# A change to a kernel

A Trainium2 kernel in Tile for eight cores. Each change is traced through the code before it is run; then its result is given, and at the end why.

## The inputs

From the reference program:

~~~python
D_MODEL = 1024
BATCH = 1
SEQ = 1024
DEPTH = 2
N_A_LAYERS = DEPTH // 2
N_B_LAYERS = DEPTH - N_A_LAYERS
MLSTM_HEADS = 8
MLSTM_QK_DIM = D_MODEL // 2 // MLSTM_HEADS
MLSTM_V_DIM = D_MODEL // MLSTM_HEADS
MLSTM_CHUNK = 64
MLSTM_SPLITS = [MLSTM_HEADS * MLSTM_QK_DIM, MLSTM_HEADS * MLSTM_QK_DIM, MLSTM_HEADS * MLSTM_V_DIM,
                MLSTM_HEADS * MLSTM_V_DIM, MLSTM_HEADS, MLSTM_HEADS]
MLSTM_IN = sum(MLSTM_SPLITS)
FOX_HEADS = 16
FOX_HEAD_DIM = D_MODEL // FOX_HEADS
FOX_BLOCK = 128
D_FF = 2816
CONV_WIDTH = 3
EPS = 1e-6
kernel_name = 'hybrid_mlstm_fox_yoco_trunk'
_drawn_inputs = setup_float32
def setup_float32(seed: int = 0) -> dict:
    key = jax.random.key(0)
    ks = jax.random.split(key, 24)
    D, H = D_MODEL, MLSTM_HEADS
    f32 = jnp.float32
    def nrm(k, shape, scale):
        return jax.random.normal(k, shape, f32) * scale
    def gain(k, shape):
        return 1.0 + 0.05 * jax.random.normal(k, shape, f32)
    x = jax.random.normal(ks[0], (BATCH, SEQ, D), f32)
    norm_mix_pre = gain(ks[1], (DEPTH, D))
    norm_mix_post = gain(ks[2], (DEPTH, D))
    norm_ffn_pre = gain(ks[3], (DEPTH, D))
    norm_ffn_post = gain(ks[4], (DEPTH, D))
    mlstm_w_in = nrm(ks[5], (N_A_LAYERS, D, MLSTM_IN), D ** -0.5)
    mlstm_b_gate = jnp.concatenate([
        nrm(ks[6], (N_A_LAYERS, H), 0.1),
        jax.random.uniform(ks[7], (N_A_LAYERS, H), f32, minval=3.0, maxval=6.0)], axis=-1)
    mlstm_norm = gain(ks[8], (N_A_LAYERS, H * MLSTM_V_DIM))
    mlstm_w_out = nrm(ks[9], (N_A_LAYERS, H * MLSTM_V_DIM, D), (H * MLSTM_V_DIM) ** -0.5)
    kv_norm = gain(ks[10], (D,))
    kv_w = nrm(ks[11], (D, 2 * D + FOX_HEADS), D ** -0.5)
    kv_b_f = jax.random.uniform(ks[12], (FOX_HEADS,), f32, minval=1.0, maxval=6.0)
    fox_w_qg = nrm(ks[13], (N_B_LAYERS, D, 2 * D), D ** -0.5)
    fox_w_out = nrm(ks[14], (N_B_LAYERS, D, D), D ** -0.5)
    ffn_w_up = nrm(ks[15], (DEPTH, D, 2 * D_FF), D ** -0.5)
    ffn_conv_w = nrm(ks[16], (DEPTH, CONV_WIDTH, 2 * D_FF), CONV_WIDTH ** -0.5)
    ffn_conv_b = nrm(ks[17], (DEPTH, 2 * D_FF), 0.02)
    ffn_w_down = nrm(ks[18], (DEPTH, D_FF, D), D_FF ** -0.5)
    return {'x': x, 'norm_mix_pre': norm_mix_pre, 'norm_mix_post': norm_mix_post,
            'norm_ffn_pre': norm_ffn_pre, 'norm_ffn_post': norm_ffn_post,
            'mlstm_w_in': mlstm_w_in, 'mlstm_b_gate': mlstm_b_gate, 'mlstm_norm': mlstm_norm,
            'mlstm_w_out': mlstm_w_out, 'kv_norm': kv_norm, 'kv_w': kv_w, 'kv_b_f': kv_b_f,
            'fox_w_qg': fox_w_qg, 'fox_w_out': fox_w_out, 'ffn_w_up': ffn_w_up,
            'ffn_conv_w': ffn_conv_w, 'ffn_conv_b': ffn_conv_b, 'ffn_w_down': ffn_w_down}
def setup_float32(seed=0):
    import zlib
    import numpy as np
    out = dict(_drawn_inputs(seed))
    spreads = {}
    factors = {}
    for name, (base, spread) in spreads.items():
        noise = np.random.default_rng([zlib.crc32(name.encode()), seed]).standard_normal(out[name].shape)
        drawn = base * np.exp(spread * noise) if base else spread * noise
        out[name] = __import__('jax').numpy.asarray(drawn.astype(out[name].dtype))
    for name, factor in factors.items():
        out[name] = (out[name] * factor).astype(out[name].dtype)
    return out
def setup_inputs():
    return {k: jnp.asarray(v).astype(jnp.bfloat16) for k, v in setup_float32(0).items()}
~~~

## The kernel

This version passes the check below. Parts that the changes do not touch are left out, as marked.

~~~python
from contextlib import ExitStack
from concourse import bass, mybir
F32 = mybir.dt.float32
BF = mybir.dt.bfloat16
ACT = mybir.ActivationFunctionType
ALU = mybir.AluOpType
AX = mybir.AxisListType
G8 = [list(range(8))]
EPS = 1e-6
D = 1024
NEG = -1.0e30
SEGS = ((0, 512), (512, 384), (896, 128))
NCH = 11
def input_shard_spec():
    c8 = ("core_a", "core_b", "hbm")
    return {"x": (None, c8, None), "mlstm_norm": (None, c8)}
def kernel(tc, ins, outs):
    nc = tc.nc
    pid = nc.partition_id()
    V, A, P, T, Y = nc.vector, nc.scalar, nc.gpsimd, nc.tensor, nc.sync
    sync_dep = mybir.DependencyInfo(mybir.DependencyClass.Sync, mybir.DependencyReason.DATA)
    with ExitStack() as es:
        cst = es.enter_context(tc.sbuf_pool(name="cst", bufs=1))
# ... lines 24 to 27 left out
        tmp = es.enter_context(tc.sbuf_pool(name="tmp", bufs=2))
        sml = es.enter_context(tc.sbuf_pool(name="sml", bufs=2))
# ... lines 30 to 32 left out
        def mm_tile(name):
            return mmp.tile([128, 1024], F32, name=name, tag="mm")
        def tp_tile(shape, dt, name):
            return tpp.tile(shape, dt, name=name, tag="tp")
        def rtile(shape, dt, name, off):
            return reg.tile(shape, dt, name=name, tag=name, offset=off)
        def r2tile(shape, dt, name, off):
            return rg2.tile(shape, dt, name=name, tag=name, offset=off)
        def after(inst, *deps):
            for d in deps:
                if d is not None:
                    tc.add_manual_dep(inst.ins, d.ins.name, sync_dep, reason="dma_gate")
            return inst
        A.preload_act_table_set("natural_log_exp_and_others")
        x_sb = cst.tile([128, D], BF, name="x_sb")
        Y.dma_start(out=x_sb[:], in_=ins["x"][0])
        nrow = cst.tile([40, 128], BF, name="nrow")
        A.dma_start(out=nrow[0:16, :], in_=ins["norm_mix_pre"].rearrange("l (k p) -> (l k) p", p=128))
        win = wts.tile([128, 8, 386], BF, name="win", tag="wqk")
# ... lines 52 to 59 left out
        bgb = cst.tile([128, 16], BF, name="bgb")
        Y.dma_start(out=bgb[:], in_=ins["mlstm_b_gate"][0:1, :].partition_broadcast(128))
        mnw = cst.tile([128, 128], BF, name="mnw")
        Y.dma_start(out=mnw[:], in_=ins["mlstm_norm"][0:1, :].partition_broadcast(128))
        ones = cst.tile([128, 128], F32, name="ones")
        V.memset(ones[:], 1.0)
        idf = cst.tile([128, 128], F32, name="idf")
        P.affine_select(idf[:], ones[:], pattern=[[-1, 128]], compare_op=ALU.is_equal, fill=0.0, base=0, channel_multiplier=1)
        idb = cst.tile([128, 128], BF, name="idb")
        V.tensor_copy(idb[:], idf[:])
        mhalf = cst.tile([128, 8], F32, name="mhalf")
        V.memset(mhalf[:], -0.5)
        def rstd(src, name):
            r = sml.tile([128, src.shape[-1]], F32, name=name)
            P.tensor_tensor(r[:], src, mhalf[:, 0 : src.shape[-1]], ALU.pow)
            return r
        def diag(r, name, r2=None):
            d = tmp.tile([128, 128], BF, name=name, tag=name)
            if r2 is None:
                V.tensor_scalar(d[:], idb[:], r, None, ALU.mult)
            else:
                V.tensor_scalar(d[:], idb[:], r, r2, ALU.mult, ALU.mult)
            return d
        def junk():
            return tmp.tile([128, 1024], BF, name="jk", tag="jk", bufs=1)
        def warm(n):
            w = tp_tile([128, 512], F32, "warm")
            for _ in range(n):
                T.matmul(w[:], idb[:], x_sb[:, 0:512], start=True, stop=True)
        def stats(proj, wb, name, xres=None):
            st = sml.tile([128, 3, 4], F32, name="st")
            V.memset(st[:, :, 3:4], 0.0)
            V.memset(st[:, 0, 3:4], EPS)
            yw = act.tile([128, D], BF, name=name + "yw", tag="yw")
            for q, (c, n) in enumerate(SEGS):
                sl = slice(c, c + n)
                y = proj(q)
                ys = tmp.tile([128, 512], BF, name="ys", tag="ys", bufs=1)
                A.copy(ys[:, 0:n], y)
                j = junk()
                A.activation(j[:, 0:n], y, ACT.Square, scale=1.0 / 32, accum_out=st[:, 0, q : q + 1])
                V.tensor_tensor(yw[:, sl], ys[:, 0:n], wb[:, sl], ALU.mult)
                if xres is None:
                    continue
                j = junk()
                A.activation(j[:, 0:n], yw[:, sl], ACT.Square, scale=1.0 / 32, accum_out=st[:, 1, q : q + 1])
                j = tmp.tile([128, 512], BF, name="jv", tag="jv", bufs=1)
                V.tensor_tensor_reduce(j[:, 0:n], yw[:, sl], xres[:, sl], 2.0 / D, 0.0, ALU.mult, ALU.add, st[:, 2, q : q + 1])
            sm = sml.tile([128, 3], F32, name="sm")
            k = 3 if xres is not None else 1
            V.tensor_reduce(sm[:, 0:k], st[:, 0:k, :], AX.X, ALU.add)
            return yw, sm
        def turned(xb, dB, yw=None, dA=None):
            hps = [tp_tile([128, 4, 128], F32, "hps") for _ in range(2)]
            for kt in range(8):
                sl = slice(kt * 128, kt * 128 + 128)
                o = hps[kt // 4][:, kt % 4, :]
                T.matmul(o, xb[:, sl], dB[:], start=True, stop=yw is None)
                if yw is not None:
                    T.matmul(o, yw[:, sl], dA[:], start=False, stop=True)
            return hps
        def post(proj, xres, xb, s0, wb, name):
            yw, sm = stats(proj, wb, name, xres)
            warm(12)
            r = rstd(sm[:, 0:1], "r1")
            u = sml.tile([128, 1], F32, name="u")
            V.scalar_tensor_tensor(u[:], sm[:, 1:2], r[:], sm[:, 2:3], ALU.mult, ALU.add)
            s1 = sml.tile([128, 1], F32, name="s1")
            V.scalar_tensor_tensor(s1[:], u[:], r[:], s0, ALU.mult, ALU.add)
            t1 = sml.tile([128, 1], F32, name="t1")
            V.tensor_scalar(t1[:], s1[:], 0.0, EPS, ALU.max, ALU.add)
            r2 = rstd(t1[:], "r2")
            dB = diag(r2[:], "dB")
            dA = diag(r[:], "dA", r2[:])
            return r, yw, s1, turned(xb, dB, yw, dA)
        def update(r, yw, xres, name):
            x1 = xres if name != "a" else act.tile([128, D], F32, name=name + "x", tag="xr")
            x1b = act.tile([128, D], BF, name=name + "xb", tag="xb")
            V.scalar_tensor_tensor(x1[:], yw[:], r[:], xres[:], ALU.mult, ALU.add)
            A.copy(x1b[:], x1[:])
            return x1, x1b
        def gather(hps, wcol):
            halls = [rtile([128, 8, 256], BF, f"hall{p}", p * 4096) for p in range(4)]
            srcs = [r2tile([128, 256], BF, f"hs{p}", 512 * p) for p in range(4)]
            if wcol is None:
                for p in range(2):
                    A.copy(srcs[p][:], hps[0][:, 2 * p : 2 * p + 2, :])
                    V.tensor_copy(srcs[2 + p][:], hps[1][:, 2 * p : 2 * p + 2, :])
            else:
                for p in range(2):
                    for q in range(2):
                        kt = 2 * p + q
                        A.activation(
                            srcs[p][:, q * 128 : q * 128 + 128], hps[0][:, kt, :], ACT.Copy, scale=ncol[:, wcol + kt : wcol + kt + 1]
                        )
                    V.tensor_tensor(
                        srcs[2 + p][:].rearrange("p (k t) -> p k t", k=2),
                        hps[1][:, 2 * p : 2 * p + 2, :],
                        ncol[:, wcol + 4 + 2 * p : wcol + 6 + 2 * p].unsqueeze(2).broadcast_to([128, 2, 128]),
                        ALU.mult,
                    )
            with tc.collective(replica_groups=G8, shared_outs=[h[:] for h in halls], sems=4) as cc:
                incs = []
                for p in range(4):
                    incs.append(
                        cc.remote_dma_broadcast_einops(halls[p][:], srcs[p][:], remote_sem=cc.sems[p], repeat="R p f -> S p R f")
                    )
                for p in range(4):
                    cc.wait_inc(cc.sems[p], incs[p], acquire=[halls[p][:]])
            return halls
        def hrhs(halls, kt, hf):
            o = (kt % 2) * 128
            return halls[kt // 2][:, 4 * hf : 4 * hf + 4, o : o + 128]
        def hlhs(halls, kt, r):
            o = (kt % 2) * 128
            return halls[kt // 2][:, r, o : o + 128]
        def a2a(dst, src):
            with tc.collective(replica_groups=G8, shared_outs=[dst], sems=1) as cc:
                n = cc.remote_dma_broadcast_einops(dst, src, remote_sem=cc.sems[0], rearrange="R p S f -> S p R f")
                cc.wait_inc(cc.sems[0], n, acquire=[dst])
        def out_proj(mixA, wo, then=None):
            def seg(q):
                c, n = SEGS[q]
                y = mm_tile("yo")
                for r in range(8):
                    m = T.matmul(y[:, 0:n], mixA[:, r, :], wo[:, r, c : c + n], start=r == 0, stop=r == 7)
                if q == 0 and then:
                    then(m)
                return y[:, 0:n]
            return seg
        def log_sigmoid(z, n, name):
            az = sml.tile([128, n], F32, name=name + "az")
            V.scalar_tensor_tensor(az[:], z, -1.0, z, ALU.mult, ALU.min)
            e = sml.tile([128, n], F32, name=name + "e")
            A.activation(e[:], az[:], ACT.Exp)
            A.activation(e[:], e[:], ACT.Ln, bias=ones[:, 0:1])
            lf = sml.tile([128, n], F32, name=name + "lf")
            V.scalar_tensor_tensor(lf[:], z, 0.0, e[:], ALU.min, ALU.subtract)
            return lf
        def cumsum(lf, nh, name):
            n = nh * 8
            cs = tp_tile([128, 2 * n], F32, name + "cs")
            T.matmul(cs[:, 0:n], utri[:], lf, start=True, stop=True)
            T.matmul(cs[:, n : 2 * n], ones[:], lf, start=True, stop=True)
            inc = sml.tile([128, nh, 9], F32, name=name + "inc")
            V.memset(inc[:, :, 0:1], 0.0)
            for h in range(nh):
                V.tensor_tensor_scan(inc[:, h, 1:9], ones[:, 0:8], cs[:, n + 8 * h : n + 8 * h + 8], 0.0, ALU.mult, ALU.add)
            F = sml.tile([128, nh, 8], F32, name=name + "F")
            V.tensor_tensor(F[:], cs[:, 0:n].rearrange("p (h b) -> p h b", b=8), inc[:, :, 0:8], ALU.add)
            return F
        def split3(src, dst, name):
            cur = src
            for k in range(3):
                V.tensor_copy(dst(k), cur)
                if k < 2:
                    nx = sml.tile(list(src.shape), F32, name=f"{name}r{k}")
                    V.tensor_tensor(nx[:], cur, dst(k), ALU.subtract)
                    cur = nx[:]
        PAIRS = {0: ((0, 1), (2, 3)), 1: ((0, 1), (2, 3), (4, 5), (6, 7))}
        def piece(i, hf):
            t0 = max(128 * i, 512 * hf)
            return t0, 512 * hf + 512 - t0
        j = junk()
        ss = sml.tile([128, 2], F32, name="ss")
        A.activation(j[:, 0:512], x_sb[:, 0:512], ACT.Square, scale=1.0 / 32, accum_out=ss[:, 0:1])
        jv = tmp.tile([128, 512], BF, name="jv", tag="jv", bufs=1)
        V.tensor_tensor_reduce(jv[:], x_sb[:, 512:1024], x_sb[:, 512:1024], 1.0 / D, 0.0, ALU.mult, ALU.add, ss[:, 1:2])
        t0e = sml.tile([128, 1], F32, name="t1")
        V.tensor_scalar(t0e[:], ss[:, 0:1], ss[:, 1:2], EPS, ALU.add, ALU.add)
        r0 = rstd(t0e[:], "r2")
        s0 = cst.tile([128, 1], F32, name="s0")
        V.tensor_add(s0[:], ss[:, 0:1], ss[:, 1:2])
        tpn = tp_tile([128, 40], BF, "tpn")
        T.transpose(tpn[:, 0:16], nrow[0:16, :], idb[:16, :16])
        ncol = cst.tile([128, 40], F32, name="ncol")
# ... lines 236 to 238 left out
        hps = turned(x_sb, dB)
        H = gather(hps, 0)
        warm(8)
        utri = cst.tile([128, 128], F32, name="utri")
        P.affine_select(utri[:], ones[:], pattern=[[1, 128]], compare_op=ALU.is_ge, fill=0.0, base=0, channel_multiplier=-1)
        mkp = cst.tile([128, 128], F32, name="mkp")
        V.tensor_scalar(mkp[:], utri[:], NEG, -NEG, ALU.mult, ALU.add)
        mktb = cst.tile([128, 128], BF, name="mktb")
        V.tensor_scalar(mktb[:], mkp[:], -1.0, None, ALU.mult)
        mkrb = cst.tile([128, 128], BF, name="mkrb")
# ... lines 249 to 251 left out
        sel24 = cst.tile([24, 8, 128], BF, name="sel24")
# ... lines 253 to 267 left out
        after(Y.dma_start(out=win[:, :, 128:256], in_=w_in[:, :, bass.ds(pid * 128 + 2048, 128)]), first_mm)
        wo = [wts.tile([128, 8, D], BF, name="wo0", tag="wo")]
        def load_wo(t, src, *dep):
            sv = src.rearrange("(r p) d -> p r d", p=128)
            for q in range(4):
                after(Y.dma_start(out=t[:, 2 * q : 2 * q + 2, :], in_=sv[:, 2 * q : 2 * q + 2, :]), *dep)
        def load_up(l, c, *dep):
            w = wts.tile([128, 8, 512], BF, name=f"wup{l}_{c}", tag=f"wup{c}")
            src = ins["ffn_w_up"][l].rearrange("(k p) c -> p k c", p=128)
            for gv in range(2):
                c0 = gv * 2816 + c * 256
                after(Y.dma_start(out=w[:, :, gv * 256 : gv * 256 + 256], in_=src[:, :, c0 : c0 + 256]), *dep)
            return w
        def load_down(l, c, *dep):
            w = rtile([128, 2, D], BF, f"wdn{l}_{c}", c * 4096)
            src = ins["ffn_w_down"][l].rearrange("(f p) d -> p f d", p=128)
            after(Y.dma_start(out=w[:], in_=src[:, 2 * c : 2 * c + 2, :]), *dep)
            return w
        wpost = []
        def load_wpost(nm, l, *dep):
            t = cst.tile([128, D], BF, name=f"{nm}{l}", tag="wpost", bufs=2)
            after(Y.dma_start(out=t[:], in_=ins[nm][l : l + 1, :].partition_broadcast(128)), *dep)
            wpost.append(t)
        load_wpost("norm_mix_post", 0)
        load_wo(wo[0], ins["mlstm_w_out"][0])
        wup = [[load_up(0, 0)]]
        cwr = act.tile([44, 2, 4, 128], BF, name="cwr", tag="yw")
        for l in range(2):
            Y.dma_start(out=cwr[:, l, 0:3, :], in_=ins["ffn_conv_w"][l].rearrange("j (t p) -> t j p", p=128))
            Y.dma_start(out=cwr[:, l, 3, :], in_=ins["ffn_conv_b"][l].rearrange("(t p) -> t p", p=128))
        bfx = cst.tile([128, 2], BF, name="bfx")
        Y.dma_start(out=bfx[:], in_=ins["kv_b_f"].rearrange("(o c) -> o c", o=1)[:, bass.ds(pid * 2, 2)].partition_broadcast(128))
        load_wpost("norm_ffn_post", 0)
        wup[0] += [load_up(0, 1)]
        wkq = wts.tile([128, 8, 514], BF, name="wkq", tag="wqk")
        kvw = ins["kv_w"].rearrange("(k p) c -> p k c", p=128)
        qgw = ins["fox_w_qg"][0].rearrange("(k p) c -> p k c", p=128)
        Y.dma_start(out=wkq[:, :, 0:128], in_=kvw[:, :, bass.ds(pid * 128, 128)])
        Y.dma_start(out=wkq[:, :, 128:256], in_=kvw[:, :, bass.ds(pid * 128 + 1024, 128)])
        Y.dma_start(out=wkq[:, :, 256:258], in_=kvw[:, :, bass.ds(pid * 2 + 2048, 2)])
        Y.dma_start(out=wkq[:, :, 258:386], in_=qgw[:, :, bass.ds(pid * 128 + 1024, 128)])
        Y.dma_start(out=wkq[:, :, 386:514], in_=qgw[:, :, bass.ds(pid * 128, 128)])
        wup[0] += [load_up(0, c) for c in range(2, 5)]
        mnh = cst.tile([128, 128], F32, name="mnh")
        sgw = r2tile([128, 8, 128], BF, "sgw", 6208)
        def o_proj(ops, rs):
            for r in rs:
                for kt in range(8):
                    T.matmul(ops[:, r % 4 * 128 : r % 4 * 128 + 128], hlhs(H, kt, r), win[:, kt, 128:256], start=kt == 0, stop=kt == 7)
        vaug = r2tile([128, 8, 130], BF, "vaug", 4096)
        V.memset(vaug[:, :, 128:129], 1.0)
        bgf = cst.tile([128, 2], F32, name="bgf")
        V.tensor_copy(bgf[:, 0:1], bgb[:, bass.ds(pid, 1)])
        V.tensor_copy(bgf[:, 1:2], bgb[:, bass.ds(pid + 8, 1)])
        gz = act.tile([128, 8, 2], F32, name="gz")
        for rg in range(2):
# ... lines 324 to 330 left out
        for rg in range(2):
            pv = vps[rg][:].rearrange("p (r c) -> p r c", c=256)
            A.copy(vaug[:, rg * 4 : rg * 4 + 4, 0:128], pv[:, :, 0:128])
        qT = rtile([64, D], BF, "qT", 24576)
        kT = rtile([64, D], BF, "kT", 26624)
        V.tensor_scalar(qT[:, 0:512], qk[0:64, 0:512], 0.125, None, ALU.mult)
        Ff = cumsum(lf[:], 1, "lm")
        o_proj(opa, (2, 3))
        ac = act.tile([128, 8], F32, name="ac")
        V.tensor_sub(ac[:], gz[:, :, 0], Ff[:, 0, :])
        a3 = sml.tile([128, 24], BF, name="a3")
        split3(ac[:], lambda k: a3[:, 8 * k : 8 * k + 8], "sa")
        atp = tp_tile([24, 128], BF, "atp")
        T.transpose(atp[:], a3[:], idb[:])
        opb = mm_tile("opb")
        o_proj(opb, (4, 5, 6, 7))
        aT = sml.tile([24, 128], BF, name="aT")
        V.tensor_copy(aT[:], atp[:])
        abc = mm_tile("abc")
        for b in range(8):
            T.matmul(abc[:, b * 128 : b * 128 + 128], sel24[:, b, :], aT[:], start=True, stop=True)
        Mb = rtile([128, D], F32, "Mb", 16384)
        for hf in range(2):
            sl = slice(hf * 512, hf * 512 + 512)
            V.tensor_tensor_scan(
                Mb[:, sl], ones[:, 0:1].broadcast_to([128, 512]), abc[:, sl], 0.0 if hf == 0 else Mb[:, 511:512], ALU.mult, ALU.max
            )
        A.copy(kT[:, 0:512], qk[64:128, 0:512])
        A.activation(qT[:, 512:1024], qk[0:64, 512:1024], ACT.Copy, scale=0.125)
        A.copy(kT[:, 512:1024], qk[64:128, 512:1024])
        th = junk()
        A.activation(th[:, 0:512], opa[:], ACT.Tanh, scale=0.5)
        A.activation(th[:, 512:1024], opb[:, 0:512], ACT.Tanh, scale=0.5)
        hsT = r2tile([128, 8, 128], BF, "hsT", 0)
        hsA = r2tile([128, 8, 128], BF, "hsA", 2048)
        where = [{}, {}]
        enm = act.tile([128, 8], F32, name="enm")
        def st_unit(hf, pi):
            ps = mm_tile("stp")
            dx = rtile([128, D], BF, f"dx{pi % 2}", 28672 + 2048 * (pi % 2))
            pt = rtile([128, D], BF, f"pt{hf}{pi}", 32768 + 2048 * (2 * hf + pi))
            o = 0
            for i in PAIRS[hf][pi]:
                t0, w = piece(i, hf)
                T.matmul(ps[:, o : o + w], kT[:, 128 * i : 128 * i + 128], qT[:, t0 : t0 + w], start=True, stop=True)
                A.activation(dx[:, o : o + w], Mb[:, t0 : t0 + w], ACT.Exp, bias=ac[:, i : i + 1], scale=-1.0)
                if 128 * i >= 512 * hf:
                    dd = dx[:, o : o + 128]
                    P.affine_select(dd, dd, pattern=[[1, 128]], compare_op=ALU.is_ge, fill=0.0, base=0, channel_multiplier=-1)
                where[hf][i] = (pt, o, t0)
                o += w
            V.tensor_tensor(pt[:, 0:o], ps[:, 0:o], dx[:, 0:o], ALU.mult)
        def exp_neg_m():
            mcp = tp_tile([128, 8], F32, "mcp")
            for b in range(8):
                T.matmul(mcp[:, b : b + 1], Mb[:, b * 128 : b * 128 + 128], idf[:, 0:1], start=True, stop=True)
            mt = sml.tile([128, 8], F32, name="mt")
            V.tensor_tensor(mt[:], Ff[:, 0, :], mcp[:], ALU.add)
            A.activation(enm[:], mt[:], ACT.Exp, scale=-1.0)
        def num(hf):
            nps = mm_tile("nps")
            for jj in range(4):
                jb = 4 * hf + jj
                for i in range(jb + 1):
                    pt, o, t0 = where[hf][i]
                    c = o + 128 * jb - t0
                    T.matmul(nps[:, jj * 256 : jj * 256 + 129], pt[:, c : c + 128], vaug[:, i, 0:129], start=i == 0, stop=i == jb)
            return nps
        def head_norm(hf, nps):
            nv = nps[:].rearrange("p (j c) -> p j c", c=256)
            ss4 = sml.tile([128, 4], F32, name="ss4")
            den = sml.tile([128, 4], F32, name="den")
            A.activation(den[:], nv[:, :, 128], ACT.Abs)
            for jj in range(4):
                j = junk()
                A.activation(j[:, 0:128], nv[:, jj, 0:128], ACT.Square, accum_out=ss4[:, jj : jj + 1])
            V.tensor_tensor(den[:], den[:], enm[:, 4 * hf : 4 * hf + 4], ALU.max)
            V.scalar_tensor_tensor(den[:], den[:], EPS, den[:], ALU.mult, ALU.mult)
            V.scalar_tensor_tensor(den[:], ss4[:], 1.0 / 128, den[:], ALU.mult, ALU.add)
            return rstd(den[:], "r4")
        def head_out(hf, nps, ff):
            nv = nps[:].rearrange("p (j c) -> p j c", c=256)
            hs = tmp.tile([128, 4, 128], BF, name="hs", tag="ho")
            tpt = tp_tile([128, 512], BF, "hst")
            for jj in range(4):
                V.scalar_tensor_tensor(hs[:, jj, :], nv[:, jj, 0:128], ff[:, jj : jj + 1], sgw[:, 4 * hf + jj, :], ALU.mult, ALU.mult)
            for jj in range(4):
                T.transpose(tpt[:, jj * 128 : jj * 128 + 128], hs[:, jj, :], idb[:])
            for g in range(2):
                A.copy(hsT[:, 4 * hf + 2 * g : 4 * hf + 2 * g + 2, :], tpt[:, g * 256 : g * 256 + 256].rearrange("p (j c) -> p j c", c=128))
        st_unit(0, 0)
        st_unit(0, 1)
        V.tensor_scalar(mnh[:], mnw[:], 0.5, None, ALU.mult)
        V.scalar_tensor_tensor(
            sgw[:], th[:].rearrange("p (r c) -> p r c", c=128), 1.0, mnh[:].unsqueeze(1).broadcast_to([128, 8, 128]), ALU.add, ALU.mult
        )
        st_unit(1, 0)
        exp_neg_m()
        n0 = num(0)
        st_unit(1, 1)
        st_unit(1, 2)
        st_unit(1, 3)
        f0 = head_norm(0, n0)
        n1 = num(1)
        f1 = head_norm(1, n1)
        head_out(0, n0, f0)
        head_out(1, n1, f1)
        A.preload_act_table_set("gelu_apprx_tanh_and_others")
        a2a(hsA[:], hsT[:])
        tpn = tp_tile([128, 40], BF, "tpn")
        T.transpose(tpn[:], nrow[:], idb[:40, :40])
        V.tensor_copy(ncol[:, 16:40], tpn[:, 16:40])
        cw = []
        for l in range(2):
            c = cst.tile([128, 4, 44], F32, name=f"cw{l}")
            cwp = tp_tile([128, 4, 44], BF, "cwp")
            for g in range(4):
                T.transpose(cwp[:, g, :], cwr[:, l, g, :], idb[:44, :44])
            V.tensor_copy(c[:], cwp[:])
            cw.append(c)
        for kt in range(8):
            V.tensor_scalar(wkq[:, kt, 0:258], wkq[:, kt, 0:258], ncol[:, 32 + kt : 33 + kt], None, ALU.mult)
            V.tensor_scalar(wkq[:, kt, 258:514], wkq[:, kt, 258:514], ncol[:, 8 + kt : 9 + kt], None, ALU.mult)
        hal = act.tile([128, 9, 16], BF, name="hal")
        V.memset(hal[:, 0:1, :], 0.0)
        def ffn(hps, l, wcol, name, mid, upd):
            hb = act.tile([128, 8, 2], BF, name=name + "hb", tag="hb")
            for g in range(2):
                V.tensor_tensor(
                    hb[:, 4 * g : 4 * g + 4, :],
                    hps[g][:, :, 126:128],
                    ncol[:, wcol + 4 * g : wcol + 4 * g + 4].unsqueeze(2).broadcast_to([128, 4, 2]),
                    ALU.mult,
                )
            with tc.collective(replica_groups=G8, shared_outs=[hal[:, 1:9, :]], sems=1) as cc:
                n = cc.remote_dma_broadcast_einops(
                    hal[:, 1:9, :], hb[:].rearrange("p k t -> p (k t)"), remote_sem=cc.sems[0], repeat="R p f -> S p R f"
                )
                cc.wait_inc(cc.sems[0], n, acquire=[hal[:, 1:9, :]])
            hT = r2tile([128, 8, 130], BF, name + "hT", 5632)
            V.tensor_tensor(
                hT[:, 4:8, 2:130], hps[1][:], ncol[:, wcol + 4 : wcol + 8].unsqueeze(2).broadcast_to([128, 4, 128]), ALU.mult
            )
            for kt in range(4):
                A.activation(hT[:, kt, 2:130], hps[0][:, kt, :], ACT.Copy, scale=ncol[:, wcol + kt : wcol + kt + 1])
            res = upd()
            halo = V.tensor_copy(hT[:, :, 0:2], hal[:, bass.ds(pid, 1), :].rearrange("p o (k t) -> p (o k) t", t=2))
            mid(halo)
            gall = r2tile([128, 22, 128], BF, name + "g", 0)
            def gate(c, ys):
                gl = tmp.tile([128, 2, 128], F32, name="gl", tag="gl")
                A.activation(gl[:], ys[0][:], ACT.Gelu_apprx_tanh)
                (V if c == NCH - 1 else P).tensor_tensor(gall[:, 2 * c : 2 * c + 2, :], gl[:], ys[1][:], ALU.mult)
            prev = None
            for c in range(NCH):
                u = mm_tile("up")
                w = wup[l][c]
                for gv in range(2):
                    for q in range(2):
# ... lines 490 to 494 left out
                ys = [tmp.tile([128, 2, 128], F32, name=f"cy{gv}", tag=f"cy{gv}") for gv in range(2)]
                for gv in range(2):
                    y = ys[gv]
                    us = tmp.tile([128, 2, 130], F32, name=f"us{gv}", tag=f"us{gv}")
# ... lines 499 to 519 left out
            def seg(q):
                c, n = SEGS[q]
                y2 = mm_tile("ydn")
                for f in range(22):
                    T.matmul(y2[:, 0:n], gall[:, f, :], wdn[l][f // 2][:, f % 2, c : c + n], start=f == 0, stop=f == 21)
                return y2[:, 0:n]
            return seg, res
        wdn = []
        def mid0(halo):
            wup[0] += [load_up(0, c, halo) for c in range(7, NCH)]
            wdn.append([load_down(0, c, halo) for c in range(NCH)])
            wo.append(wts.tile([128, 8, D], BF, name="wo1", tag="wo"))
            load_wpost("norm_mix_post", 1)
            load_wo(wo[1], ins["fox_w_out"][0], halo)
        def mid1(halo):
            load_wpost("norm_ffn_post", 1)
            wdn.append([load_down(1, c, halo) for c in range(NCH)])
        warm(8)
        r, yw, s1, hps = post(out_proj(hsA, wo[0], lambda m: wup[0].extend([load_up(0, c, m) for c in (5, 6)])), x_sb, x_sb, s0[:], wpost[0], "a")
        y1, (x1, x1b) = ffn(hps, 0, 16, "f0", mid0, lambda: update(r, yw, x_sb, "a"))
        r, yw, s2, hps = post(y1, x1, x1b, s1[:], wpost[1], "b")
        H = gather(hps, None)
        warm(9)
        x2, x2b = update(r, yw, x1, "b")
        vps = [mm_tile("vps0"), mm_tile("vps1")]
        kps = mm_tile("kps")
        first_mm = None
        for kt in range(8):
            for r_ in range(8):
                c0 = (r_ % 4) * 256
                m = T.matmul(vps[r_ // 4][:, c0 : c0 + 130], hlhs(H, kt, r_), wkq[:, kt, 128:258], start=kt == 0 and c0 % 512 == 0, stop=kt == 7 and c0 % 512 > 0)
                first_mm = first_mm or m
            for hf in range(2):
                T.matmul(kps[:, hf * 512 : hf * 512 + 512], wkq[:, kt, 0:128], hrhs(H, kt, hf), start=kt == 0, stop=kt == 7)
        wup.append([load_up(1, c, first_mm) for c in range(NCH)])
        va2 = r2tile([128, 8, 2, 66], BF, "va2", 4096)
        V.memset(va2[:, :, :, 64:65], 2.0)
        bfxf = cst.tile([128, 2], F32, name="bfxf")
        V.tensor_copy(bfxf[:], bfx[:])
        c6 = act.tile([128, 8, 2, 32], BF, name="c6")
        V.memset(c6[:], 0.0)
        c6v = c6[:].rearrange("p b h c -> p h b c")
        fz = act.tile([128, 2, 8], F32, name="fz")
# ... lines 563 to 570 left out
        kTh = [rtile([99, D], BF, f"kTh{h}", 16384 + 2048 * h) for h in range(2)]
        qTh = [[rtile([99, 512], BF, f"qTh{h}{hf}", 20480 + 1024 * (2 * h + hf)) for hf in range(2)] for h in range(2)]
        for h in range(2):
            P.memset(kTh[h][64:96, :], 0.0)
            P.memset(kTh[h][64:65, :], 1.0)
            for hf in range(2):
                P.memset(qTh[h][hf][64:96, :], 0.0)
                P.memset(qTh[h][hf][96:99, :], 1.0)
        qps = [tp_tile([128, 512], F32, "qps0")]
        def q_proj(hf, kts):
            for kt in kts:
                T.matmul(qps[hf][:, 0:512], wkq[:, kt, 386:514], hrhs(H, kt, hf), start=kt == 0, stop=kt == 7)
        q_proj(0, range(5))
        lf2 = log_sigmoid(fz[:].rearrange("p h b -> p (h b)"), 16, "lx")
        A.copy(kTh[0][0:64, 0:512], kps[0:64, 0:512])
        Cc = cumsum(lf2[:], 2, "lx")
        q_proj(0, range(5, 8))
        qps.append(mm_tile("qps1"))
        q_proj(1, range(8))
        for rg in range(2):
            pv = vps[rg][:].rearrange("p (r c) -> p r c", c=256)
            for h in range(2):
                A.copy(va2[:, 4 * rg : 4 * rg + 4, h, 0:64], pv[:, :, h * 64 : h * 64 + 64])
        A.activation(qTh[0][0][0:64, :], qps[0][0:64, :], ACT.Copy, scale=0.125)
        sg = r2tile([128, 8, 128], BF, "sgx", 6208)
        gps = mm_tile("gps")
        def g_proj(rs):
            for r_ in rs:
                for kt in range(8):
                    T.matmul(gps[:, r_ * 128 : r_ * 128 + 128], hlhs(H, kt, r_), wkq[:, kt, 258:386], start=kt == 0, stop=kt == 7)
        nC = sml.tile([128, 2, 8], F32, name="nC")
        V.tensor_scalar(nC[:], Cc[:], -1.0, None, ALU.mult)
        split3(nC[:], lambda k: c6v[:, :, :, k], "sc")
        ctp = tp_tile([35, 1024], BF, "ctp")
        for b in range(8):
            T.transpose(ctp[:, b * 128 : b * 128 + 128], c6[:, b, :, :].rearrange("p h c -> p (h c)")[:, 0:35], idb[:])
        V.tensor_copy(kTh[1][0:64, 0:512], kps[64:128, 0:512])
        V.tensor_scalar(qTh[1][0][0:64, :], qps[0][64:128, :], 0.125, None, ALU.mult)
        for hf in range(2):
            sl = slice(hf * 512, hf * 512 + 512)
            A.copy(kTh[0][96:99, sl], ctp[0:3, sl])
            V.tensor_copy(kTh[1][96:99, sl], ctp[32:35, sl])
            if hf == 0:
                A.copy(kTh[0][0:64, 512:1024], kps[0:64, 512:1024])
                A.activation(kTh[1][0:64, 512:1024], kps[64:128, 512:1024], ACT.Copy)
        A.activation(qTh[0][1][0:64, :], qps[1][0:64, 0:512], ACT.Copy, scale=0.125)
        V.tensor_scalar(qTh[1][1][0:64, :], qps[1][64:128, 0:512], 0.125, None, ALU.mult)
        def pass1(h, hf):
            mx = sml.tile([128, 4], F32, name="mx")
            def block(jj):
                jb = 4 * hf + jj
                ps = mm_tile("s1")
                w = 128 * jb + 128
                for c0 in range(0, w, 512):
                    cn = min(512, w - c0)
                    last = c0 + cn == w
                    T.matmul(
                        ps[:, c0 : c0 + cn], qTh[h][hf][:, 128 * jj : 128 * jj + 128], kTh[h][:, c0 : c0 + cn], start=True, stop=not last
                    )
                    if last:
                        T.matmul(ps[:, w - 128 : w], idb[:], mkrb[:], start=False, stop=True)
                V.tensor_reduce(mx[:, jj : jj + 1], ps[:, 0:w], AX.X, ALU.max)
            def rows():
                nmb = sml.tile([128, 4], BF, name="nmb")
                V.tensor_scalar(nmb[:], mx[:], -1.0, None, ALU.mult)
                mr = tp_tile([128, 512], F32, "mr")
                for jj in range(4):
                    T.matmul(mr[64:65, jj * 128 : jj * 128 + 128], nmb[:, jj : jj + 1], idb[:], start=True, stop=True)
                A.copy(qTh[h][hf][64:65, :], mr[64:65, :])
            return [lambda jj=jj: block(jj) for jj in range(4)], rows
        og = [tmp.tile([128, 4, 128], BF, name=f"og{hf}", tag="ho") for hf in range(2)]
# ... lines 642 to 658 left out
        def pv(h, hf):
            op = tp_tile([128, 4, 66], F32, "op")
            for jj in range(4):
                jb = 4 * hf + jj
                for i in range(jb + 1):
                    pt, o, t0 = where2[h, hf, i]
                    c = o + 128 * jb - t0
                    T.matmul(op[:, jj, 0:65], pt[:, c : c + 128], va2[:, i, h, 0:65], start=i == 0, stop=i == jb)
            rs = sml.tile([128, 4], F32, name="rs")
            V.reciprocal(rs[:], op[:, :, 64])
            for jj in range(4):
                V.scalar_tensor_tensor(
                    og[hf][:, jj, h * 64 : h * 64 + 64], op[:, jj, 0:64], rs[:, jj : jj + 1], sg[:, 4 * hf + jj, h * 64 : h * 64 + 64], ALU.mult, ALU.mult
                )
        def turn(hf):
            tpt = tp_tile([128, 512], BF, "ogt")
            for jj in range(4):
                T.transpose(tpt[:, jj * 128 : jj * 128 + 128], og[hf][:, jj, :], idb[:])
            A.copy(ogT[:, 4 * hf : 4 * hf + 4, :], tpt[:].rearrange("p (j c) -> p j c", c=128))
        (a00, r00), (a10, r10), (a01, r01), (a11, r11) = pass1(0, 0), pass1(1, 0), pass1(0, 1), pass1(1, 1)
        b00, b10, b01, b11 = pass2(0, 0), pass2(1, 0), pass2(0, 1), pass2(1, 1)
        def g_out():
            th = junk()
            A.activation(th[:], gps[:], ACT.Tanh, scale=0.5)
            P.tensor_scalar(sg[:].rearrange("p r c -> p (r c)"), th[:], 1.0, None, ALU.add)
        gch = [lambda k=k: g_proj((2 * k, 2 * k + 1)) for k in range(4)]
        order = [a00[0], a00[1], gch[0], a00[2], a00[3], gch[1], a10[0], a10[1], r00, gch[2], a10[2], a10[3], gch[3], g_out]
        order += [a01[0], b00[0], r10, a01[1], b00[1], a01[2], b10[0], a01[3], b10[1]]
        order += [a11[0], r01, lambda: pv(0, 0), a11[1], b01[0], a11[2], b01[1], lambda: pv(1, 0), a11[3], b01[2], b01[3]]
        order += [lambda: turn(0), r11, b11[0], b11[1], lambda: pv(0, 1), b11[2], b11[3], lambda: pv(1, 1), lambda: turn(1)]
        for step in order:
            step()
        A.preload_act_table_set("gelu_apprx_tanh_and_others")
        ogA = r2tile([128, 8, 128], BF, "ogA", 2048)
        a2a(ogA[:], ogT[:])
        warm(8)
        r, yw, s3, hps = post(out_proj(ogA, wo[1]), x2, x2b, s2[:], wpost[2], "c")
        y3, (x3, _) = ffn(hps, 1, 24, "f1", mid1, lambda: update(r, yw, x2, "c"))
        yw, sm = stats(y3, wpost[3], "l")
        r = rstd(sm[:, 0:1], "r1")
        outv = outs[0][0].rearrange("(r p) f -> p r f", p=128)
        fins = [rtile([128, 8, 512], BF, f"fin{p}", 8192 * p) for p in range(2)]
        xo = act.tile([128, D], BF, name="xo", tag="xb")
        for p in range(2):
# ... lines 703 to 716 left out
~~~

## The check

Each version is built for the chip and then run in the instruction-level simulator with its race detector on. The run must end, and the outputs must be finite and agree with the reference within bounds. A version can fail by a data race, a semaphore race, a deadlock, NaN or inf, wrong values, a read of memory that it has not written, or a refusal by the build. The simulator fills memory that was never written with NaN and refuses most reads of bytes that still belong to an earlier tile. Tile gives a tile its slot at its first write; tiles of one tag take their slots in the order in which the code first writes them, while other ready work may be reordered; a deadlock over slots is found when the kernel is built.

## Change 1, to the kernel above

~~~diff
--- before.py
+++ after.py
@@ -101,9 +101,12 @@
                 V.tensor_tensor(yw[:, sl], ys[:, 0:n], wb[:, sl], ALU.mult)
                 if xres is None:
                     continue
-                j = junk()
-                A.activation(j[:, 0:n], yw[:, sl], ACT.Square, scale=1.0 / 32, accum_out=st[:, 1, q : q + 1])
                 j = tmp.tile([128, 512], BF, name="jv", tag="jv", bufs=1)
+                if q == 2:
+                    j2 = junk()
+                    A.activation(j2[:, 0:n], yw[:, sl], ACT.Square, scale=1.0 / 32, accum_out=st[:, 1, q : q + 1])
+                else:
+                    V.tensor_tensor_reduce(j[:, 0:n], yw[:, sl], yw[:, sl], 1.0 / D, 0.0, ALU.mult, ALU.add, st[:, 1, q : q + 1])
                 V.tensor_tensor_reduce(j[:, 0:n], yw[:, sl], xres[:, sl], 2.0 / D, 0.0, ALU.mult, ALU.add, st[:, 2, q : q + 1])
             sm = sml.tile([128, 3], F32, name="sm")
             k = 3 if xres is not None else 1
@@ -118,9 +121,11 @@
                 if yw is not None:
                     T.matmul(o, yw[:, sl], dA[:], start=False, stop=True)
             return hps
-        def post(proj, xres, xb, s0, wb, name):
+        def post(proj, xres, xb, s0, wb, name, fill=None):
             yw, sm = stats(proj, wb, name, xres)
-            warm(12)
+            if fill:
+                fill()
+            warm(10)
             r = rstd(sm[:, 0:1], "r1")
             u = sml.tile([128, 1], F32, name="u")
             V.scalar_tensor_tensor(u[:], sm[:, 1:2], r[:], sm[:, 2:3], ALU.mult, ALU.add)
@@ -307,7 +312,7 @@
         Y.dma_start(out=wkq[:, :, 256:258], in_=kvw[:, :, bass.ds(pid * 2 + 2048, 2)])
         Y.dma_start(out=wkq[:, :, 258:386], in_=qgw[:, :, bass.ds(pid * 128 + 1024, 128)])
         Y.dma_start(out=wkq[:, :, 386:514], in_=qgw[:, :, bass.ds(pid * 128, 128)])
-        wup[0] += [load_up(0, c) for c in range(2, 5)]
+        wup[0] += [load_up(0, c) for c in range(2, 4)]
         mnh = cst.tile([128, 128], F32, name="mnh")
         sgw = r2tile([128, 8, 128], BF, "sgw", 6208)
         def o_proj(ops, rs):
@@ -342,13 +347,15 @@
         split3(ac[:], lambda k: a3[:, 8 * k : 8 * k + 8], "sa")
         atp = tp_tile([24, 128], BF, "atp")
         T.transpose(atp[:], a3[:], idb[:])
-        opb = mm_tile("opb")
-        o_proj(opb, (4, 5, 6, 7))
         aT = sml.tile([24, 128], BF, name="aT")
         V.tensor_copy(aT[:], atp[:])
         abc = mm_tile("abc")
         for b in range(8):
             T.matmul(abc[:, b * 128 : b * 128 + 128], sel24[:, b, :], aT[:], start=True, stop=True)
+        opb = mm_tile("opb")
+        o_proj(opb, (4, 5, 6, 7))
+        tpn = tp_tile([128, 40], BF, "tpn")
+        T.transpose(tpn[:], nrow[:], idb[:40, :40])
         Mb = rtile([128, D], F32, "Mb", 16384)
         for hf in range(2):
             sl = slice(hf * 512, hf * 512 + 512)
@@ -381,82 +388,91 @@
                 o += w
             V.tensor_tensor(pt[:, 0:o], ps[:, 0:o], dx[:, 0:o], ALU.mult)
         def exp_neg_m():
-            mcp = tp_tile([128, 8], F32, "mcp")
-            for b in range(8):
-                T.matmul(mcp[:, b : b + 1], Mb[:, b * 128 : b * 128 + 128], idf[:, 0:1], start=True, stop=True)
-            mt = sml.tile([128, 8], F32, name="mt")
-            V.tensor_tensor(mt[:], Ff[:, 0, :], mcp[:], ALU.add)
-            A.activation(enm[:], mt[:], ACT.Exp, scale=-1.0)
+            md = rtile([128, 8, 128], F32, "md", 20480)
+            P.tensor_tensor(
+                md[:], Mb[:].rearrange("p (j c) -> p j c", c=128), idf[:].unsqueeze(1).broadcast_to([128, 8, 128]), ALU.mult
+            )
+            def rest():
+                mt = sml.tile([128, 8], F32, name="mt")
+                V.tensor_reduce(mt[:], md[:], AX.X, ALU.add)
+                V.tensor_tensor(mt[:], Ff[:, 0, :], mt[:], ALU.add)
+                A.activation(enm[:], mt[:], ACT.Exp, scale=-1.0)
+            return rest
         def num(hf):
-            nps = mm_tile("nps")
+            nps = [mm_tile("nps")] if hf == 0 else [mm_tile("npa"), mm_tile("npb")]
             for jj in range(4):
                 jb = 4 * hf + jj
                 for i in range(jb + 1):
                     pt, o, t0 = where[hf][i]
                     c = o + 128 * jb - t0
-                    T.matmul(nps[:, jj * 256 : jj * 256 + 129], pt[:, c : c + 128], vaug[:, i, 0:129], start=i == 0, stop=i == jb)
+                    T.matmul(nps[jj // 2 if hf else 0][:, jj * 256 : jj * 256 + 129], pt[:, c : c + 128], vaug[:, i, 0:129], start=i == 0, stop=i == jb)
             return nps
         def head_norm(hf, nps):
-            nv = nps[:].rearrange("p (j c) -> p j c", c=256)
             ss4 = sml.tile([128, 4], F32, name="ss4")
             den = sml.tile([128, 4], F32, name="den")
-            A.activation(den[:], nv[:, :, 128], ACT.Abs)
             for jj in range(4):
+                nv = nps[jj // 2 if hf else 0][:].rearrange("p (j c) -> p j c", c=256)
                 j = junk()
                 A.activation(j[:, 0:128], nv[:, jj, 0:128], ACT.Square, accum_out=ss4[:, jj : jj + 1])
+                if jj == 1 or jj == 3:
+                    A.activation(den[:, jj - 1 : jj + 1], nv[:, jj - 1 : jj + 1, 128], ACT.Abs)
             V.tensor_tensor(den[:], den[:], enm[:, 4 * hf : 4 * hf + 4], ALU.max)
             V.scalar_tensor_tensor(den[:], den[:], EPS, den[:], ALU.mult, ALU.mult)
             V.scalar_tensor_tensor(den[:], ss4[:], 1.0 / 128, den[:], ALU.mult, ALU.add)
             return rstd(den[:], "r4")
         def head_out(hf, nps, ff):
-            nv = nps[:].rearrange("p (j c) -> p j c", c=256)
             hs = tmp.tile([128, 4, 128], BF, name="hs", tag="ho")
             tpt = tp_tile([128, 512], BF, "hst")
             for jj in range(4):
+                nv = nps[jj // 2 if hf else 0][:].rearrange("p (j c) -> p j c", c=256)
                 V.scalar_tensor_tensor(hs[:, jj, :], nv[:, jj, 0:128], ff[:, jj : jj + 1], sgw[:, 4 * hf + jj, :], ALU.mult, ALU.mult)
             for jj in range(4):
                 T.transpose(tpt[:, jj * 128 : jj * 128 + 128], hs[:, jj, :], idb[:])
-            for g in range(2):
-                A.copy(hsT[:, 4 * hf + 2 * g : 4 * hf + 2 * g + 2, :], tpt[:, g * 256 : g * 256 + 256].rearrange("p (j c) -> p j c", c=128))
+            tv = tpt[:].rearrange("p (j c) -> p j c", c=128)
+            if hf == 0:
+                V.tensor_copy(hsT[:, 0:4, :], tv)
+                return None
+            return A.copy(hsT[:, 4:8, :], tv)
         st_unit(0, 0)
         st_unit(0, 1)
+        m_rest = exp_neg_m()
+        st_unit(1, 0)
+        n0 = num(0)
+        st_unit(1, 1)
+        st_unit(1, 2)
+        st_unit(1, 3)
+        m_rest()
+        f0 = head_norm(0, n0)
         V.tensor_scalar(mnh[:], mnw[:], 0.5, None, ALU.mult)
         V.scalar_tensor_tensor(
             sgw[:], th[:].rearrange("p (r c) -> p r c", c=128), 1.0, mnh[:].unsqueeze(1).broadcast_to([128, 8, 128]), ALU.add, ALU.mult
         )
-        st_unit(1, 0)
-        exp_neg_m()
-        n0 = num(0)
-        st_unit(1, 1)
-        st_unit(1, 2)
-        st_unit(1, 3)
-        f0 = head_norm(0, n0)
         n1 = num(1)
+        head_out(0, n0, f0)
         f1 = head_norm(1, n1)
-        head_out(0, n0, f0)
-        head_out(1, n1, f1)
+        ev = head_out(1, n1, f1)
         A.preload_act_table_set("gelu_apprx_tanh_and_others")
         a2a(hsA[:], hsT[:])
-        tpn = tp_tile([128, 40], BF, "tpn")
-        T.transpose(tpn[:], nrow[:], idb[:40, :40])
+        wup[0] += [load_up(0, c, ev) for c in (4, 5)]
         V.tensor_copy(ncol[:, 16:40], tpn[:, 16:40])
-        cw = []
-        for l in range(2):
-            c = cst.tile([128, 4, 44], F32, name=f"cw{l}")
-            cwp = tp_tile([128, 4, 44], BF, "cwp")
-            for g in range(4):
-                T.transpose(cwp[:, g, :], cwr[:, l, g, :], idb[:44, :44])
-            V.tensor_copy(c[:], cwp[:])
-            cw.append(c)
         for kt in range(8):
             V.tensor_scalar(wkq[:, kt, 0:258], wkq[:, kt, 0:258], ncol[:, 32 + kt : 33 + kt], None, ALU.mult)
             V.tensor_scalar(wkq[:, kt, 258:514], wkq[:, kt, 258:514], ncol[:, 8 + kt : 9 + kt], None, ALU.mult)
+        cw = []
+        def conv_cols():
+            for l in range(2):
+                c = cst.tile([128, 4, 44], F32, name=f"cw{l}")
+                cwp = tp_tile([128, 4, 44], BF, "cwp")
+                for g in range(4):
+                    T.transpose(cwp[:, g, :], cwr[:, l, g, :], idb[:44, :44])
+                V.tensor_copy(c[:], cwp[:])
+                cw.append(c)
         hal = act.tile([128, 9, 16], BF, name="hal")
         V.memset(hal[:, 0:1, :], 0.0)
         def ffn(hps, l, wcol, name, mid, upd):
             hb = act.tile([128, 8, 2], BF, name=name + "hb", tag="hb")
             for g in range(2):
-                V.tensor_tensor(
+                gate_dma = V.tensor_tensor(
                     hb[:, 4 * g : 4 * g + 4, :],
                     hps[g][:, :, 126:128],
                     ncol[:, wcol + 4 * g : wcol + 4 * g + 4].unsqueeze(2).broadcast_to([128, 4, 2]),
@@ -473,9 +489,10 @@
             )
             for kt in range(4):
                 A.activation(hT[:, kt, 2:130], hps[0][:, kt, :], ACT.Copy, scale=ncol[:, wcol + kt : wcol + kt + 1])
+            warm(6)
+            halo = V.tensor_copy(hT[:, :, 0:2], hal[:, bass.ds(pid, 1), :].rearrange("p o (k t) -> p (o k) t", t=2))
             res = upd()
-            halo = V.tensor_copy(hT[:, :, 0:2], hal[:, bass.ds(pid, 1), :].rearrange("p o (k t) -> p (o k) t", t=2))
-            mid(halo)
+            mid(gate_dma)
             gall = r2tile([128, 22, 128], BF, name + "g", 0)
             def gate(c, ys):
                 gl = tmp.tile([128, 2, 128], F32, name="gl", tag="gl")
@@ -526,7 +543,7 @@
             return seg, res
         wdn = []
         def mid0(halo):
-            wup[0] += [load_up(0, c, halo) for c in range(7, NCH)]
+            wup[0] += [load_up(0, c, halo) for c in range(6, NCH)]
             wdn.append([load_down(0, c, halo) for c in range(NCH)])
             wo.append(wts.tile([128, 8, D], BF, name="wo1", tag="wo"))
             load_wpost("norm_mix_post", 1)
@@ -535,7 +552,7 @@
             load_wpost("norm_ffn_post", 1)
             wdn.append([load_down(1, c, halo) for c in range(NCH)])
         warm(8)
-        r, yw, s1, hps = post(out_proj(hsA, wo[0], lambda m: wup[0].extend([load_up(0, c, m) for c in (5, 6)])), x_sb, x_sb, s0[:], wpost[0], "a")
+        r, yw, s1, hps = post(out_proj(hsA, wo[0]), x_sb, x_sb, s0[:], wpost[0], "a", conv_cols)
         y1, (x1, x1b) = ffn(hps, 0, 16, "f0", mid0, lambda: update(r, yw, x_sb, "a"))
         r, yw, s2, hps = post(y1, x1, x1b, s1[:], wpost[1], "b")
         H = gather(hps, None)
@@ -586,12 +603,11 @@
         Cc = cumsum(lf2[:], 2, "lx")
         q_proj(0, range(5, 8))
         qps.append(mm_tile("qps1"))
-        q_proj(1, range(8))
+        q_proj(1, range(4))
         for rg in range(2):
             pv = vps[rg][:].rearrange("p (r c) -> p r c", c=256)
             for h in range(2):
                 A.copy(va2[:, 4 * rg : 4 * rg + 4, h, 0:64], pv[:, :, h * 64 : h * 64 + 64])
-        A.activation(qTh[0][0][0:64, :], qps[0][0:64, :], ACT.Copy, scale=0.125)
         sg = r2tile([128, 8, 128], BF, "sgx", 6208)
         gps = mm_tile("gps")
         def g_proj(rs):
@@ -604,17 +620,18 @@
         ctp = tp_tile([35, 1024], BF, "ctp")
         for b in range(8):
             T.transpose(ctp[:, b * 128 : b * 128 + 128], c6[:, b, :, :].rearrange("p h c -> p (h c)")[:, 0:35], idb[:])
+        q_proj(1, range(4, 8))
         V.tensor_copy(kTh[1][0:64, 0:512], kps[64:128, 0:512])
-        V.tensor_scalar(qTh[1][0][0:64, :], qps[0][64:128, :], 0.125, None, ALU.mult)
-        for hf in range(2):
-            sl = slice(hf * 512, hf * 512 + 512)
-            A.copy(kTh[0][96:99, sl], ctp[0:3, sl])
-            V.tensor_copy(kTh[1][96:99, sl], ctp[32:35, sl])
-            if hf == 0:
-                A.copy(kTh[0][0:64, 512:1024], kps[0:64, 512:1024])
-                A.activation(kTh[1][0:64, 512:1024], kps[64:128, 512:1024], ACT.Copy)
+        A.copy(kTh[0][0:64, 512:1024], kps[0:64, 512:1024])
+        A.copy(kTh[0][96:99, 0:512], ctp[0:3, 0:512])
+        V.tensor_copy(kTh[1][96:99, 0:512], ctp[32:35, 0:512])
+        A.copy(kTh[0][96:99, 512:1024], ctp[0:3, 512:1024])
+        V.tensor_copy(kTh[1][96:99, 512:1024], ctp[32:35, 512:1024])
         A.activation(qTh[0][1][0:64, :], qps[1][0:64, 0:512], ACT.Copy, scale=0.125)
-        V.tensor_scalar(qTh[1][1][0:64, :], qps[1][64:128, 0:512], 0.125, None, ALU.mult)
+        A.activation(kTh[1][0:64, 512:1024], kps[64:128, 512:1024], ACT.Copy)
+        A.activation(qTh[1][1][0:64, :], qps[1][64:128, 0:512], ACT.Copy, scale=0.125)
+        A.activation(qTh[0][0][0:64, :], qps[0][0:64, :], ACT.Copy, scale=0.125)
+        A.activation(qTh[1][0][0:64, :], qps[0][64:128, :], ACT.Copy, scale=0.125)
         def pass1(h, hf):
             mx = sml.tile([128, 4], F32, name="mx")
             def block(jj):
@@ -681,11 +698,11 @@
             th = junk()
             A.activation(th[:], gps[:], ACT.Tanh, scale=0.5)
             P.tensor_scalar(sg[:].rearrange("p r c -> p (r c)"), th[:], 1.0, None, ALU.add)
-        gch = [lambda k=k: g_proj((2 * k, 2 * k + 1)) for k in range(4)]
-        order = [a00[0], a00[1], gch[0], a00[2], a00[3], gch[1], a10[0], a10[1], r00, gch[2], a10[2], a10[3], gch[3], g_out]
-        order += [a01[0], b00[0], r10, a01[1], b00[1], a01[2], b10[0], a01[3], b10[1]]
-        order += [a11[0], r01, lambda: pv(0, 0), a11[1], b01[0], a11[2], b01[1], lambda: pv(1, 0), a11[3], b01[2], b01[3]]
-        order += [lambda: turn(0), r11, b11[0], b11[1], lambda: pv(0, 1), b11[2], b11[3], lambda: pv(1, 1), lambda: turn(1)]
+        g = [lambda k=k: g_proj((k,)) for k in range(8)]
+        order = [g[0], g[1], a01[0], g[2], a01[1], g[3], a01[2], g[4], a01[3], g[5], a11[0], r01, g[6], a11[1], g[7], g_out, b01[0]]
+        order += [a11[2], b01[1], a11[3], b01[2], a00[0], r11, b01[3], a00[1], b11[0], a00[2], b11[1], a00[3], lambda: pv(0, 1)]
+        order += [b11[2], r00, a10[0], b11[3], a10[1], b00[0], a10[2], b00[1], a10[3], lambda: pv(1, 1), r10, lambda: pv(0, 0)]
+        order += [b10[0], b10[1], lambda: turn(1), lambda: pv(1, 0), lambda: turn(0)]
         for step in order:
             step()
         A.preload_act_table_set("gelu_apprx_tanh_and_others")
~~~

### Trace

1. Hunks in order.
 - `stats`: for segments 0 and 1 the squared sum moves from ACT with `junk()` to a `tensor_tensor_reduce` into `jv`; segment 2 keeps ACT, with `j2`.
 - `post`: `fill` argument, `warm(10)` instead of `warm(12)`.
 - Early `load_up` covers chunks 2, 3.
 - `abc` is written before `opb`; the 40-column `tpn` transpose moves up (tags `mm`, `tp`).
 - `exp_neg_m` uses `md` in `reg` at 20480 and P instead of PSUM `mcp`; `num(1)` uses `npa`, `npb`; Abs splits in two; `hsT` copies move to V and A; `sgw` moves after `head_norm(0)`; loads 4, 5 are gated by `ev`; `conv_cols` delays the `cwr` reads.
 - `ffn`: gate becomes the `hb` write, `warm(6)` added, halo before `upd`.
 - `mid0` loads 6 to 10; `out_proj` loses its lambda.
 - FoX: `q_proj(1)` in halves, copies rearranged, new `order`.

2. `stats`. `scale=1.0 / 32` squared is 1/1024, and the new scale is `1.0 / D` = 1/1024. The destinations `st[:, 1, 0]`, `[1]` (V) and `[2]` (A) are all written, column 3 is memset. In trips q=0 and 1 `jv` is written twice by V and is never read; it is one tile, whose write-after-write Tile tracks. The call has the same form as the one on `x_sb`, with bf16 SBUF inputs and an fp32 accumulator. Values agree.

3. Weight list. `wup[0]` becomes [0], [1], [2,3], [4,5], [6..10]: 11 entries in index order, so `wup[l][c]` is the right chunk. `ev` is the instruction returned by `A.copy(hsT[:, 4:8, :], tv)` for hf=1, which exists before the `load_up(0, c, ev)` lines.

4. `tp` slots around the early `tpn`. The count of `tp` buffers is in left-out lines; `hps` makes two live at once, so two is the smallest case. Does `tpn` starve something? `opa` is consumed 512 wide and may hold one slot; `cs`, `atp`, then `tpn` use the other. `tpn` stays until `V.tensor_copy(ncol[:, 16:40], tpn[:, 16:40])`. In between only `hst` twice: the first takes `opa`'s slot after `th`, the second after the V copy of the first. The ncol copy needs nothing from `hst`, so no circle arises.

5. `mm` slots. `vps0`, `vps1`, `kps` show at least three. With `qk` live, `abc` then `opb` take two freed ones; `abc` frees after the `Mb` scans, `opb` after the second tanh, `qk` after its copies and tanh-independent scalings, so `stp` proceeds. Later `n0` holds one while the `stp` tiles rotate over two, then `npa` and `npb` take those. `n0` frees after `head_out(0)`. Three suffice.

6. `num(1)`. For jj=0 the tile is `npa`, columns 0..128; jj=1 `npa` 256..384; jj=2 `npb` 512..640; jj=3 `npb` 768..896. `head_norm` and `head_out` use the same `jj // 2 if hf else 0`. Abs at jj=1 reads columns j=0:2 of `npa`, at jj=3 j=2:4 of `npb`; all four `den` columns are filled. For hf=0 both reads hit the single tile. No unwritten column is read.

7. `md`: [128, 8, 128] F32 is 4096 bytes, 20480..24576, between `Mb` (ends 24576−4096=20480) and `qT` (24576). Old result: column b gave `Mb[0, b*128+m]` on partition m. New: the sum over c of Mb[p, j, c]·idf[p, c] is `Mb[p, j*128+p]`. Are these equal? `sel24` produces `abc` as a row broadcast over the partitions for the old use to make sense (row 0 stood for all queries, and `dx` reads `Mb` on every partition as the same row). Its fill is left out, but that use fixes it. Zero times finite `Mb` is zero. The operands are in SBUF, so P is allowed: the Trainium skill's PSUM page bars only PSUM from GpSimd. `enm` is written by `m_rest()` before `head_norm(0)`.

8. `jk` has `bufs=1`. `th = junk()` is now read by the `sgw` instruction, traced after `head_norm(0)`, whose `junk()` Squares need that slot. Is this a deadlock? The Square waits for the release of `th`; the release waits for `sgw`; `sgw` needs `th`, `mnh` (from `mnw`) and its own region, 6208..8256 of `rg2`, above `vaug`'s end at 6176. None depends on the Squares. The V instructions of `head_norm(0)` that precede it in the text are not ready, and ready work may go ahead of them, so `sgw` is placed first. The same-tag first-write order (`th`, then the Squares) is kept. No circle of dependences; the slot wait is only a wait.

9. `cwr` has tag `yw`, and `conv_cols` reads it after `stats` writes `ayw`. If `act` has one buffer, the `ayw` write waits for the `cwr` transposes. These need `cwr`, `idb` and `tp` slots for `cwp`; in `tp` order they follow `tpn`, `hst` and `warm(8)`, none needing `yw`. `out_proj` fills at most three `yo` tiles and the transposes are independent of them. `wkq` and `win` share the tag `wqk` similarly: `wkq` is written in the text before `o_proj` reads `win`. Closed by the absence of a path from `ayw` to `cwp`. `cw` is filled inside `post` "a", before the first `ffn`.

10. `hsT`: V writes blocks 0..3, A writes 4..7, and `a2a` comes after both. PSUM reads in bf16 on V are allowed. Complete.

11. `ffn`. `gate_dma` holds the g=1 `hb` write, traced before `mid`. `load_down` now may start before the halo arrives. Does it hit live `reg` bytes? First-layer: `hall`, `Mb`, `md`, `pt` have finished readers before `hsT`; second-layer: `kTh` and the score tiles precede `ogT`. The peers' writes into `hall` were awaited by `cc.wait_inc` before its matmuls. `warm(6)` needs a `tp` slot after the `hps` readers, all above it. `upd` still precedes `gall` and later uses; `hT[:, :, 0:2]` is still written by `halo`.

12. FoX copies. `qps1` accumulates kt 0..3, then 4..7, start only at kt=0, in its own bank; the transposes between them go to `ctp`. `qps[0]` stays in a `tp` slot longer, while `lxcs` then `ctp` use the other; both release before `mr`. All of `kTh` (rows 0..63, 96..98, both halves) and four `qTh` top blocks are written, now several by ACT, in the 64-to-0 partition form already used for `kTh[1]`.

13. `order`. a01 all before r01, a11 before r11, a00 before r00, a10 before r10; b01 after r01, b11 after r11, b00 after r00, b10 after r10. pv(0,1) follows b01[3]; pv(1,1) follows b11[3]; pv(0,0) follows b00[1]; pv(1,0) follows b10[1]; each `turn` follows its two pv. `mx` has two buffers: first writes are 01, 11, then 00 after r01, then 10 after r11 and r00. `g_out` precedes every pv and follows g[7]. The eight `g_proj` groups in `gps` run one after another, so a later start clears only finished groups' bits. `og[1]` is first written before `og[0]`, two `ho` slots. pass2 is left out; its tile offsets are not seen, but any overlap among its tiles gives waits that the pv calls free.

14. No fault was found. The riskiest access is the one-slot `jk` tile `th` read after later `junk()` tiles in the text; it closes because the `sgw` line depends on nothing in `head_norm`. The forecast is a pass, with leftover risk in a build deadlock over slots and in the left-out pass2.

Verdict before the run: it passes the check (chance of passing: 84 in 100).

### Result

The version deadlocked.

~~~text
concourse.bass_interp.DeadlockException: Deadlock detected!
Tile jk_568 (needed by I-569, InstActivation from kernel.py::416) is waiting for a slot of tag 'jk' (without tag= or offset=, a tile's tag is its name) of pool 'tmp' (bufs=1); all of that tag's slots are held by jk_487.
If the tiles on a line above must be live at the same time, raise bufs= for their tag or give some of them another tag.
Core 0, ins I-571, InstActivation from kernel.py::416 deadlocked waiting for instruction I-569, InstActivation from kernel.py::416 to start in instruction I-571
Core 0, ins I-572, InstActivation from kernel.py::418 deadlocked waiting for instruction I-569, InstActivation from kernel.py::416 to start in instruction I-572
Core 0, ins I-572, InstActivation from kernel.py::418 deadlocked waiting for instruction I-571, InstActivation from kernel.py::416 to start in instruction I-572
Core 0, ins I-574, InstActivation from kernel.py::416 deadlocked waiting for instruction I-569, InstActivation from kernel.py::416 to start in instruction I-574
Core 0, ins I-574, InstActivation from kernel.py::416 deadlocked waiting for instruction I-572, InstActivation from kernel.py::418 to start in instruction I-574
Core 0, ins I-576, InstActivation from kernel.py::416 deadlocked waiting for instruction I-572, InstActivation from kernel.py::418 to start in instruction I-576
Core 0, ins I-576, InstActivation from kernel.py::416 deadlocked waiting for instruction I-574, InstA
~~~

## Trying a fix

The message names `jk_568`, wanted by I-569, the first `ACT.Square` of `head_norm(0, n0)` (kernel.py::416). Counting tiles and instructions back from it gives `jk_487` as `th`. I-571, I-574 and I-576 are the other Squares of that call and I-572 is its first Abs (kernel.py::418); the list is cut inside I-574. Tag `jk` has one slot, and the last reader of `th` is the `sgw` instruction, which the change moved below `f0 = head_norm(0, n0)`. That call's V work needs the Squares and Abs, the Squares need the slot, and `sgw` likely stands behind that V work: the printed waits show no hoisting, which steps 8 and 14 of the trace relied on. A repair that leaves `th` in the one `jk` slot can have it read before the next `junk()`. Placing `sgw` after `m_rest()` keeps it late; a second slot would cost 2048 bytes. `g_out` reads its own `th` at once.

~~~diff
--- before.py
+++ after.py
@@ -443,9 +443,9 @@
         st_unit(1, 3)
         m_rest()
-        f0 = head_norm(0, n0)
         V.tensor_scalar(mnh[:], mnw[:], 0.5, None, ALU.mult)
         V.scalar_tensor_tensor(
             sgw[:], th[:].rearrange("p (r c) -> p r c", c=128), 1.0, mnh[:].unsqueeze(1).broadcast_to([128, 8, 128]), ALU.add, ALU.mult
         )
+        f0 = head_norm(0, n0)
         n1 = num(1)
         head_out(0, n0, f0)
~~~

The last reader of `th` now precedes every Square of `head_norm`, so the slot frees without them. No bytes are added and no value changes. What the first fault may hide: `cwr` is read after `ayw` is written under tag `yw`, which closes if three `yo` and two `cwp` tiles fit; and the new `order` rests on the left-out `pass2`. Both look sound in written order, so a pass is expected. Chance of passing: 85 in 100.

The patched version passed the check.

The run confirms that placing `sgw` ahead of `head_norm(0, n0)` in the text removes the deadlock, and that nothing behind it fails the check; the patched version was not run on a chip. The patch cures the fault for the check. It gives up one detail of the change, `sgw` written after the first `head_norm`. That V held the reader back remains likely, and the `ayw` and `pass2` expectations leaned on left-out lines.

## Why change 1 failed

The rule that decides the case: a tile of a full tag waits until the holder's last reader has gone, and where an engine issues its instructions in written order, that reader cannot go ahead of instructions that wait for the tile. The first half comes from the message; that V kept its written order here is likely, since the printed waits show no hoisting. In the passing kernel `sgw` was traced before `head_norm(0)`, so the written order alone released `th`.

On a chip. The build stops while the instructions are being ordered, so no program exists and nothing reaches a chip.

The trace in hindsight. Step 8 went wrong. It named the exact slot wait, then closed it with "ready work may go ahead of them, so `sgw` is placed first". That took reordering by the scheduler for granted, and its "the slot wait is only a wait" fell with it. The setting says only that other ready work may be reordered. The diff itself showed the danger: the last reader of the single `jk` tile moved below four Squares that each take a `junk()` tile, with V instructions in between that need those Squares.

Step 14 repeated the claim as the closing argument. Step 5's "Three suffice" and step 4's use of `opa` rested on assumed slots, but the printed part of the message shows no `mm` or `tp` tile waiting, and the patched version passed without a change to either. The sums in steps 7 and 8 recount correctly: `Mb` ends at 20480, `md` at 24576, `vaug` at 6176, `sgw` at 8256.

To carry over. When a change moves the last reader of a tile below the first write of the tile that needs its slot (with `bufs=1`, the next tile of the tag), check that the traced order on each engine can release the slot; where an engine's order is fixed, the scheduler does not hoist the reader past instructions that wait for that next tile.
